# A change to a kernel

A Trainium2 kernel in raw Bass. Each change is traced through the code before it is run; then its result is given, and at the end why.

## The inputs

From the reference program:

~~~python
D_MODEL = 1024
BATCH = 1
SEQ = 1024
DEPTH = 1
CHUNK = 64
A_HEADS = 8
A_KV_HEADS = 2
A_HEAD_DIM = 64
A_GROUP = A_HEADS // A_KV_HEADS
A_WINDOW = 128
A_WIN_CHUNKS = A_WINDOW // CHUNK
A_KEYS = A_WIN_CHUNKS * CHUNK
B_HEADS = 4
B_HEAD_DIM = 128
CONV_WIDTH = 4
PEER_HEADS = 8
N_KEYS = 128
N_EXPERTS = N_KEYS * N_KEYS
PEER_QUERY_DIM = 256
PEER_TOPK = 16
PEER_TOKEN_BLOCK = 128
LN_EPS = 1e-5
NORM_EPS = 1e-6
DN_ALPHA = (2 * DEPTH) ** 0.25
DN_BETA = (8 * DEPTH) ** -0.25
A_Q_W = A_HEADS * A_HEAD_DIM
A_KV_W = A_KV_HEADS * A_HEAD_DIM
B_W = B_HEADS * B_HEAD_DIM
MIX_WIDTH = A_Q_W + B_W
IN_WIDTHS = (A_Q_W, A_KV_W, A_KV_W, 3 * B_W, B_W, B_HEADS, B_HEADS)
IN_PROJ_W = sum(IN_WIDTHS)
IN_SPLITS = tuple(int(s) for s in np.cumsum(IN_WIDTHS)[:-1])
kernel_name = 'hybrid_swa_gdn_peer_deepnorm'
_drawn_inputs = setup_inputs
def setup_inputs(seed: int = 0) -> dict:
    key = jax.random.key(seed)
    ks = jax.random.split(key, 20)
    f32 = jnp.float32
    L = DEPTH
    nrm = jax.random.normal
    x = nrm(ks[0], (BATCH, SEQ, D_MODEL), f32)
    ln_in_g = 1.0 + 0.02 * nrm(ks[1], (D_MODEL,), f32)
    ln_in_b = 0.02 * nrm(ks[2], (D_MODEL,), f32)
    col_scale = np.concatenate([np.ones(A_Q_W + A_KV_W), np.full(A_KV_W, DN_BETA),
                                np.ones(2 * B_W), np.full(B_W, DN_BETA),
                                np.ones(B_W + 2 * B_HEADS)]).astype(np.float32)
    w_in = nrm(ks[3], (L, D_MODEL, IN_PROJ_W), f32) * (D_MODEL ** -0.5) * jnp.asarray(col_scale)
    conv_w = nrm(ks[4], (L, CONV_WIDTH, 3 * B_W), f32) * (CONV_WIDTH ** -0.5)
    a_sinks = nrm(ks[5], (L, A_HEADS), f32)
    b_a_log = jnp.log(jax.random.uniform(ks[6], (L, B_HEADS), f32, minval=1.0, maxval=16.0))
    dt = jnp.exp(jax.random.uniform(ks[7], (L, B_HEADS), f32, minval=math.log(1e-3), maxval=math.log(1e-1)))
    b_dt_bias = dt + jnp.log(-jnp.expm1(-dt))
    b_norm_w = 1.0 + 0.02 * nrm(ks[8], (L, B_HEAD_DIM), f32)
    w_out = nrm(ks[9], (L, MIX_WIDTH, D_MODEL), f32) * (MIX_WIDTH ** -0.5) * DN_BETA
    ln1_g = 1.0 + 0.02 * nrm(ks[10], (L, D_MODEL), f32)
    ln1_b = 0.02 * nrm(ks[11], (L, D_MODEL), f32)
    w_query = nrm(ks[12], (L, D_MODEL, PEER_HEADS * PEER_QUERY_DIM), f32) * (D_MODEL ** -0.5)
    sub_keys = nrm(ks[13], (L, PEER_HEADS, 2, N_KEYS, PEER_QUERY_DIM // 2), f32) * ((PEER_QUERY_DIM // 2) ** -0.5)
    expert_u = nrm(ks[14], (L, N_EXPERTS, D_MODEL), f32) * (D_MODEL ** -0.5)
    expert_v = nrm(ks[15], (L, N_EXPERTS, D_MODEL), f32) * DN_BETA
    ln2_g = 1.0 + 0.02 * nrm(ks[16], (L, D_MODEL), f32)
    ln2_b = 0.02 * nrm(ks[17], (L, D_MODEL), f32)
    return {'x': x, 'ln_in_g': ln_in_g, 'ln_in_b': ln_in_b, 'w_in': w_in, 'conv_w': conv_w,
            'a_sinks': a_sinks, 'b_a_log': b_a_log, 'b_dt_bias': b_dt_bias, 'b_norm_w': b_norm_w,
            'w_out': w_out, 'ln1_g': ln1_g, 'ln1_b': ln1_b, 'w_query': w_query, 'sub_keys': sub_keys,
            'expert_u': expert_u, 'expert_v': expert_v, 'ln2_g': ln2_g, 'ln2_b': ln2_b}
def setup_inputs(seed=0):
    import zlib
    import numpy as np
    out = dict(_drawn_inputs(seed))
    spreads = {}
    factors = {'a_sinks': 4.608, 'b_norm_w': 3.216, 'ln2_g': 2.858, 'ln2_b': 2.874}
    for name, (base, spread) in spreads.items():
        noise = np.random.default_rng([zlib.crc32(name.encode()), seed]).standard_normal(out[name].shape)
        drawn = base * np.exp(spread * noise) if base else spread * noise
        out[name] = __import__('jax').numpy.asarray(drawn.astype(out[name].dtype))
    for name, factor in factors.items():
        out[name] = (out[name] * factor).astype(out[name].dtype)
    return out
~~~

## The kernel

This version passes the check below. Parts that the changes do not touch are left out, as marked.

~~~python
import concourse.bass as bass
from concourse import mybir
from contextlib import ExitStack
import numpy as np
P = 128
S = 1024
D = 1024
T = S // P
KD = D // P
CHUNK = 64
AH, AKV, AD = 8, 2, 64
BH, BD = 4, 128
TAPS = 4
PH, NK, TOPK = 8, 128, 16
SLOTS = PH * TOPK
# ... lines 16 to 24 left out
NU = 8
# ... lines 26 to 29 left out
USEG = 32
VSEG = 16
VECTOR_AT = [0, 2, 5, 8, 11, 14, 17, 19, 21, 23, 25, 27, 30, 31, 34, 36, 38, 40, 42, 43, 46, 48, 50] + [52] * 8 + [
    64, 65, 66, 67, 69, 70, 72, 73, 75, 76, 77, 78, 79, 80, 81, 82, 83, 85, 86]
# ... lines 34 to 44 stand in the diff
LATER = list(CONVS) + [c for c in range(NCHUNK) if c not in CONVS]
LOADS = list(range(NCHUNK)) + LATER
UNITS = [(c, c, 0) for c in range(NCHUNK)] + [(NCHUNK + i, c, p) for i, c in enumerate(LATER) for p in (1, 2)]
AHEAD = 2
# ... lines 49 to 59 left out
for _name, _n in (("ident", P), ("upto", P), ("after", P), ("decay_mask", P), ("ones", 1), ("chunk_of", 2),
# ... lines 61 to 64 left out
def pieces(table, half):
    return [n for n in range(NPIECE) if table[n] == half]
# ... lines 67 to 71 left out
def constant_table():
# ... lines 73 to 78 left out
    put("ident", np.eye(P, dtype=np.float32))
# ... lines 80 to 101 left out
def build(nc, consts, x, ln_in_g, ln_in_b, w_in, conv_w, a_sinks, b_a_log, b_dt_bias, b_norm_w, w_out,
# ... lines 103 to 106 left out
    with ctx:
# ... lines 108 to 110 left out
        def sem(name):
            return scope[0].enter_context(nc.semaphore(name))
        s_dve = sem("s_dve")
        s_act = sem("s_act")
# ... lines 115 to 119 left out
        ident = const("ident")
        nhalf = sb("nhalf", [P, 8])
        banks = [ctx.enter_context(nc.psum_tensor(f"bank{i}", [P, 1024], fp32)) for i in range(4)]
        proj_dram = nc.dram_tensor("proj_dram", (P, NPROJ, S), fp32).ap()
        h_dram = nc.dram_tensor("h_dram", (T, P, D), fp32).ap()
        ak_dram = nc.dram_tensor("ak_dram", (P, CHUNK + S), fp32).ap()
        gates = sb("gates", [P, 2, T, BH])
        wq = sb("wq", [P, KD, 2 * PH * P])
        s_wq = sem("s_wq")
        U = sb("U", [P, NU, D])
# ... lines 130 to 132 left out
        raw_keys = U[:, 6:8, :].rearrange("p a (i n) -> p (a i) n", n=P)
        wbuf = U[:, 0:4, :].rearrange("p b (k n) -> p b k n", n=P)
        ybuf = U[:, 4, 0:768].rearrange("p (b n) -> p b n", b=2)
# ... lines 136 to 193 left out
        def load_weights(act, load):
            for at, src in columns_of(load):
                act.dma_start(wbuf[:, load % 4, :, at:at + src.shape[2]], src).then_inc(p_w[load % 4], 16)
# ... lines 197 to 216 left out
        def act_first(act, v):
# ... lines 218 to 224 left out
            if c in CONVS:
                i = c - CONVS[0] + (TAPS - 1) * NCONV
                nc.scalar.activation(ybuf[:, u, 0:n], unit_ps[u][:, past:past + n], ACT.Copy,
                                     scale=cw[:, i:i + 1]).then_inc(p_tap0[u], 1)
# ... lines 229 to 231 left out
            if c < CONVS[0]:
                nc.scalar.copy(obuf[:, u, 0:n], unit_ps[u][:, 0:n]).then_inc(s_act, 1)
            else:
# ... lines 235 to 237 left out
                nc.scalar.activation(obuf[:, u, 0:n], ybuf[:, u, 0:n], ACT.Copy, scale=cw[:, NTAP:NTAP + 1]).then_inc(s_act, 1)
# ... lines 239 to 268 left out
        with nc.Block() as block:
            @block.sync
            def _(sp):
# ... lines 272 to 300 left out
            def _(pool):
# ... lines 302 to 311 left out
            def _(dve):
# ... lines 313 to 408 left out
            def _(pe):
# ... lines 410 to 448 left out
            def _(act):
# ... lines 450 to 456 left out
                def normalize(u):
                    act.wait_ge(s_stats[u], 1)
                    act.sem_inc(s_stats[u], -1)
                    nc.scalar.activation(xin[:, u, :], xin[:, u, :], ACT.Identity, bias=st[:, u, 15:16],
                                         scale=st[:, u, 14:15]).then_inc(s_norm[u], 1)
# ... lines 462 to 489 left out
                nc.scalar.activation(gt[:, 2, :], gt[:, 2, :], ACT.Exp, scale=-1.0).then_inc(s_act, 1)
# ... lines 491 to 503 left out
                for half in range(2):
                    act.wait_ge(s_keys_ps, 1)
                    act.sem_inc(s_keys_ps, -1)
                    nc.scalar.copy(turned_keys[:, 8 * half:8 * half + 8, :].rearrange("p a n -> p (a n)"),
                                   banks[1 - half][:, :]).then_inc(s_act, 1)
# ... lines 509 to 540 left out
        on = view(6656, BH, P)
# ... lines 542 to 561 left out
        pre = sb("pre", [P, D], c=b)
# ... lines 563 to 565 left out
        h1n = sb("h1n", [P, D], c=b)
        h1c = sb("h1c", [P, D], c=b)
# ... lines 568 to 573 left out
        egate = sb("egate", [P, SLOTS], c=b)
# ... lines 575 to 577 left out
        gl = sb("gl", [P, SLOTS], c=b)
        actT = sb("actT", [P, P], c=b)
        turned_query = V[:, 4, :].rearrange("p (b k n) -> p b k n", b=2, n=P)
        st2 = sb("st2", [P, 16], c=b)
        b0 = banks[0]
        g = [banks[1][:, 0:512], banks[1][:, 512:1024], banks[2][:, 0:512], banks[2][:, 512:1024]]
        acc_ps = banks[3]
# ... lines 585 to 590 left out
        MX, SE, DEN, RD = att[:, 0:8], att[:, 8:16], att[:, 16:24], att[:, 24:32]
# ... lines 592 to 672 left out
        g_u = [sem(f"g_u{k}") for k in range(NU)]
        g_v = [sem(f"g_v{k}") for k in range(NV)]
        g_ufree = [sem(f"g_ufree{k}") for k in range(NU // 2)]
# ... lines 676 to 679 left out
        g_dots = sem("g_dots")
        g_gelu = sem("g_gelu")
        g_w = sem("g_w")
        g_wT = sem("g_wT")
# ... lines 684 to 689 stand in the diff
        t_root_in = sem("t_root_in")
        t_root = sem("t_root")
        t_norm_in = sem("t_norm_in")
        t_normed = sem("t_normed")
        t_ln = sem("t_ln")
# ... lines 695 to 697 left out
        t_free = sem("t_free")
# ... lines 699 to 702 left out
        rows = bass.IndirectOffsetOnAxis
        def u_arrived(t, c):
            if isinstance(t, int) and t == 0:
                return 16 * (c // NU) + 16
            return (t * 16 + 4 + c // NU) * 16 + 16
# ... lines 708 to 713 left out
        with nc.Block() as block:
            @block.sync
            def _(sp):
# ... lines 717 to 727 left out
                def more_loads(t):
                    sp.wait_ge(b_pr_done, 1)
                    sp.sem_inc(b_pr_done, -1)
                    sp.dma_start(pre[:, :], h_dram[t]).then_inc(b_pre_in, 16)
# ... lines 732 to 737 left out
                    sp.dma_start(h1n[:, :], wo_v[KD - 1]).then_inc(b_wo_last, 16)
# ... lines 739 to 741 left out
                def store(t):
                    sp.wait_ge(t_out, 1)
                    sp.sem_inc(t_out, -1)
                    sp.dma_start(out[0, bass.ts(t, P), :], pre[:, :]).then_inc(t_stored, 16)
# ... lines 746 to 753 left out
                with sp.Fori(0, T - 3) as t:
# ... lines 755 to 758 left out
                for t in range(T - 3, T - 1):
                    store(t)
                    sp.sem_inc(t_free, 1)
                store(T - 1)
            @block.gpsimd
            def _(pool):
                def u_row(e, c):
                    if c % 2 == 0:
                        pool.wait_ge(g_ufree[c // 2 % (NU // 2)], 1)
                        pool.sem_inc(g_ufree[c // 2 % (NU // 2)], -1)
                    pool.indirect_dma_start(U[:, c % NU, :], None, expert_u[0],
                                            rows(ap=eidx[:, e, c:c + 1], axis=0)).then_inc(g_u[c % NU], 16)
                def v_row(e, c):
# ... lines 772 to 775 left out
                    pool.indirect_dma_start(V[:, c % NV, :], None, expert_v[0],
                                            rows(ap=eidxT[:, e, token:token + 1], axis=0)).then_inc(g_v[c % NV], 16)
                def v_wide(e, c):
# ... lines 779 to 786 left out
                    else:
# ... lines 788 to 790 left out
                        pool.indirect_dma_start(U[:, c % 16 - 8, :], None, expert_v[0], index).then_inc(g_u[c % 16 - 8], 16)
# ... lines 792 to 830 left out
            def _(pe):
# ... lines 832 to 902 left out
                def norm_rows(r, s_ready):
                    for i in range(2):
                        for c in range(KD):
                            j = (r + i) * KD + c
                            last = nc.tensor.matmul(banks[1 + i][:, c * P:(c + 1) * P],
                                                    ident[0:4 * KD, j:j + 1].to_broadcast([4 * KD, P]),
                                                    lnr[:, :], start=True, stop=True)
                    last.then_inc(s_ready, 1)
# ... lines 911 to 922 left out
                def route(i):
                    half, group = i % 2, i // 2
# ... lines 925 to 932 left out
                def piece(n, t, folded=True):
                    if n == 0:
# ... lines 935 to 942 left out
                        nc.tensor.matmul(g[3][:, 4:8], const("after"), gate, start=True, stop=True)
# ... lines 944 to 946 left out
                        nc.tensor.transpose(g[3][:, 128:256], raw[:, AV, :], ident).then_inc(b_tok_raw, 1)
                        scores(0)
                    elif n == 2:
# ... lines 950 to 960 left out
                        nc.tensor.matmul(g[3], ident, per_head(const("decay_mask")), start=False, stop=True).then_inc(b_arg, 1)
# ... lines 962 to 968 left out
                        nc.tensor.matmul(g[2], const("after"), bI, start=True, stop=True).then_inc(b_kk, 1)
# ... lines 970 to 987 left out
                    elif n == 10:
# ... lines 989 to 996 left out
                        for i in range(4):
                            last = nc.tensor.transpose(b0[:, 512 + i * P:512 + (i + 1) * P], ytok[:, i * P:(i + 1) * P], ident)
# ... lines 999 to 1015 left out
                    elif n == 16:
                        pe.wait_ge(b_on_ready, 1)
                        pe.sem_inc(b_on_ready, -1)
                        for i in range(4):
                            last = nc.tensor.transpose(g[1][:, i * P:(i + 1) * P], on[:, i, :], ident)
# ... lines 1021 to 1035 left out
                    elif n == 20:
                        pe.wait_ge(b_o_done, 1)
                        pe.sem_inc(b_o_done, -1)
                        norm_rows(0, b_rows_ps)
                    elif n == 22:
                        pe.wait_ge(b_h1, 1)
                        pe.sem_inc(b_h1, -1)
                        for k in range(KD):
                            last = nc.tensor.transpose(b0[:, k * P:(k + 1) * P], h1n[:, k * P:(k + 1) * P], ident)
# ... lines 1045 to 1064 left out
                    elif n == 48:
                        pe.wait_ge(b_fex, 1)
                        pe.sem_inc(b_fex, -1)
                        nc.tensor.transpose(b0[:, P:2 * P], flat(fex), ident).then_inc(b_fexT, 1)
# ... lines 1069 to 1071 left out
                def turn_query(u):
                    hp, half = u // 2, u % 2
                    for i in range(4):
                        last = nc.tensor.transpose(acc_ps[:, i * P:(i + 1) * P], wq[:, 4 * half + i, hp * P:(hp + 1) * P], ident)
                    last.then_inc(w_x, 1)
                def fold(u):
# ... lines 1078 to 1080 left out
                        turn_query(u + 1)
                    pe.wait_ge(w_yfree, 1)
                    pe.sem_inc(w_yfree, -1)
                    for i in range(4):
# ... lines 1085 to 1100 stand in the diff
                        pe.sem_inc(g_zb[i // 4 % 2], -1)
                    in_u = wide and i % 4 >= 2
                    buf = [(U[:, 4 * (i % 2) + j, :] if in_u else V[:, 4 * (i % 2) + j, :]) for j in range(4)]
                    for j in range(4):
                        c = 4 * i + j
                        pe.wait_ge(g_u[c % NU] if in_u else g_v[c % NV], wide_arrived(t, c) if wide else v_arrived(t, c))
                    for n in range(2):
                        for j in range(4):
                            last = nc.tensor.matmul(acc_ps[NSTEP * j:NSTEP * j + NSTEP, 512 * n:512 * n + 512],
# ... lines 1110 to 1116 left out
                    if i == NSTEP - 1:
# ... lines 1118 to 1122 left out
                        pe.sem_inc(g_accps, 1)
# ... lines 1124 to 1126 left out
                        last.then_inc(g_vfree[i % 2], 1)
                def boundary_rows():
                    pe.wait_ge(t_lnfree, 1)
                    pe.sem_inc(t_lnfree, -1)
# ... lines 1131 to 1147 stand in the diff
                for n in range(NPIECE):
                    piece(n, 0, False)
                    for v in units_beside(n):
                        pe_unit(pe, v)
# ... lines 1152 to 1157 left out
                for s in range(USEG):
                    at(TENSOR_AT, 2 * s, 1)
                    at(TENSOR_AT, 2 * s + 1, 1)
# ... lines 1161 to 1170 left out
                for s in range(VSEG):
                    weighted(0, s, True)
                    at(TENSOR_AT, 2 * (USEG + s), 1)
                    at(TENSOR_AT, 2 * (USEG + s) + 1, 1)
                for s in range(USEG):
                    at(TENSOR_ALL, 2 * s, 2)
                    at(TENSOR_ALL, 2 * s + 1, 2)
# ... lines 1178 to 1185 stand in the diff
                    weighted(T - 1, i, True)
                boundary_rows()
                norm_rows(2, t_ln)
                boundary_rows()
            @block.scalar
            def _(act):
                def probs(hh):
                    act.wait_ge(b_sc_s, 1)
                    act.sem_inc(b_sc_s, -1)
                    for i in range(4):
                        h = 4 * hh + i
                        nc.scalar.activation(pr[:, i, CHUNK:CHUNK + 192], sc[:, i, :], ACT.Exp, bias=MX[:, h:h + 1],
                                             scale=float(AD) ** -0.5, accum_out=DEN[:, h:h + 1]).then_inc(s_act, 1)
# ... lines 1199 to 1205 left out
                def turned():
                    act.wait_ge(b_prT_ps, 1)
                    act.sem_inc(b_prT_ps, -1)
                    nc.scalar.copy(flat(prT), b0[:, :]).then_inc(b_prT_done, 1)
                def level():
                    act.wait_ge(b_lvP, 1)
                    act.sem_inc(b_lvP, -1)
                    nc.scalar.copy(flat(Pm), g[0]).then_inc(b_lvPs, 1)
                def piece(n, t, folded=True):
                    if n == 0:
# ... lines 1216 to 1219 left out
                        nc.scalar.copy(vtok[:, 0, :], g[3][:, 128:256]).then_inc(s_act, 1)
# ... lines 1221 to 1228 left out
                    elif n == 2:
                        act.wait_ge(b_tokT, 1)
                        act.sem_inc(b_tokT, -1)
                        nc.scalar.copy(flat(qk_ch[:, 0:8, :]), banks[1][:, :]).then_inc(s_act, 1)
                        nc.scalar.copy(flat(qk_ch[:, 8:12, :]), g[2]).then_inc(s_act, 1)
# ... lines 1234 to 1248 left out
                    elif n == 10:
# ... lines 1250 to 1253 left out
                        nc.scalar.copy(flat(wk), banks[1][:, :]).then_inc(b_wk_done, 1)
                        act.wait_ge(b_yaT_ps, 1)
                        act.sem_inc(b_yaT_ps, -1)
                        nc.scalar.copy(flat(yT[:, 0:4, :]), b0[:, 512:1024]).then_inc(b_yT_a, 1)
# ... lines 1258 to 1269 left out
                    elif n == 21:
                        act.wait_ge(b_norm_in, 1)
                        act.sem_inc(b_norm_in, -1)
                        nc.scalar.activation(pre[:, :], pre[:, :], ACT.Identity, bias=stb[:, 15:16], scale=stb[:, 14:15]).then_inc(b_normed, 1)
                    elif n == 22:
                        act.wait_ge(b_h1T_ps, 1)
                        act.sem_inc(b_h1T_ps, -1)
                        nc.scalar.copy(flat(h1T), b0[:, :]).then_inc(b_h1T, 1)
                    elif n == 26 and not folded:
                        act.wait_ge(b_q_ps, 1)
                        act.sem_inc(b_q_ps, -1)
                        nc.scalar.copy(flat(qT[:, 0:8, :]), banks[1][:, :]).then_inc(b_qT_a, 1)
                    elif n == 30 and not folded:
                        act.wait_ge(b_q_ps, 1)
                        act.sem_inc(b_q_ps, -1)
                        nc.scalar.copy(flat(qT[:, 8:16, :]), banks[2][:, :]).then_inc(b_qT, 1)
# ... lines 1286 to 1289 left out
                def fold_in(u):
                    act.wait_ge(w_x, 1)
                    act.sem_inc(w_x, -1)
                    nc.scalar.copy(turned_query[:, u % 2, :, :].rearrange("p k n -> p (k n)"), acc_ps[:, 0:512]).then_inc(w_xc, 1)
                def fold_out(u):
                    hp, half = u // 2, u % 2
                    act.wait_ge(w_y, 1)
                    act.sem_inc(w_y, -1)
                    nc.scalar.copy(wq[:, 4 * half:4 * half + 4, hp * P:(hp + 1) * P],
                                   acc_ps[:, 512:1024].rearrange("p (k n) -> p k n", n=P)).then_inc(w_yfree, 1)
                columns = actT[:, :].rearrange("p (j q s) -> p q s j", j=4, s=4)
                def fill(q):
# ... lines 1302 to 1312 stand in the diff
                    act.wait_ge(s_act, 1)
                    act.sem_inc(s_act, -1)
                    fill(0)
                    fill(1)
                def root():
                    act.wait_ge(t_root_in, 1)
                    act.sem_inc(t_root_in, -1)
                    nc.scalar.activation(st2[:, 14:15], st2[:, 14:15], ACT.Sqrt).then_inc(t_root, 1)
                def norm():
                    act.wait_ge(t_norm_in, 1)
                    act.sem_inc(t_norm_in, -1)
                    nc.scalar.activation(pre[:, :], pre[:, :], ACT.Identity, bias=st2[:, 15:16], scale=st2[:, 14:15]).then_inc(t_normed, 1)
# ... lines 1325 to 1335 stand in the diff
                            at(SCALAR_ALL, 2 * s + 1, t + 1)
                        if 4 <= s <= 24 and s % 4 == 0:
                            fill(1 + s // 4)
                act.sem_inc(g_zfree, 2)
                for v in units_beside(-1):
                    act_first(act, v)
                for n in range(NPIECE):
# ... lines 1343 to 1347 left out
                    if n == 47:
# ... lines 1349 to 1352 left out
                        for k in range(NU // 2):
                            act.sem_inc(g_ufree[k], 1)
                for s in range(USEG):
                    at(SCALAR_AT, 2 * s, 1)
                    at(SCALAR_AT, 2 * s + 1, 1)
# ... lines 1358 to 1360 left out
                            if u > 0:
                                fold_out(u - 1)
                    elif s == FOLD_SLOT + 4 * PH // FOLDS:
# ... lines 1364 to 1370 stand in the diff
                    at(SCALAR_AT, 2 * (USEG + s), 1)
                    at(SCALAR_AT, 2 * (USEG + s) + 1, 1)
                for s in range(USEG):
                    at(SCALAR_ALL, 2 * s, 2)
                    at(SCALAR_ALL, 2 * s + 1, 2)
# ... lines 1376 to 1388 stand in the diff
            def _(dve):
                def soften(hh):
                    dve.wait_ge(b_sc_ps, 1)
                    dve.sem_inc(b_sc_ps, -1)
                    for i in range(4):
                        nc.vector.scalar_tensor_tensor(sc[:, i, :], const("dist"), -float(AD) ** 0.5 * 2.0 ** -(4 * hh + i + 1),
                                                       b0[:, 256 * i:256 * i + 192], ALU.mult, ALU.add).then_inc(s_dve, 1)
# ... lines 1396 to 1404 left out
                    nc.vector.tensor_scalar(mx, mx, -float(AD) ** -0.5, None, ALU.mult).then_inc(s_dve, 1)
# ... lines 1406 to 1415 left out
                def divide(hh):
# ... lines 1417 to 1427 left out
                    nc.vector.tensor_tensor(ytok[:, 256 * hh:256 * hh + 256].rearrange("p (h d) -> p h d", d=AD),
                                            b0[:, 0:256].rearrange("p (h d) -> p h d", d=AD), bc3(r, AD), ALU.mult).then_inc(s_dve, 1)
                    dve.wait_ge(s_dve, 1)
                    dve.sem_inc(s_dve, -1)
                def mask(l):
                    nc.vector.tensor_tensor(ML[:, l % 2, :, :], MT, per_head(const("level")[:, l * P:(l + 1) * P]), ALU.mult).then_inc(s_dve, 1)
# ... lines 1434 to 1436 left out
                def grow(l):
                    if l == 0:
                        dve.wait_ge(b_lvP0, 1)
                        dve.sem_inc(b_lvP0, -1)
                        nc.vector.tensor_tensor(X, per_head(ident), heads(g[0]), ALU.subtract).then_inc(s_dve, 1)
                        nc.vector.tensor_tensor(XT, per_head(ident), ML[:, 0, :, :], ALU.subtract).then_inc(s_dve, 1)
# ... lines 1443 to 1459 left out
                def new_state(c):
                    nc.vector.tensor_tensor(St[:, :, :], St[:, :, :], bc3(e_last[:, 4 * c:4 * c + 4]), ALU.mult).then_inc(s_dve, 1)
# ... lines 1462 to 1466 left out
                def statistics(x, st, s_root_in):
                    for half in range(2):
                        nc.vector.bn_stats(st[:, 6 * half:6 * half + 6], x[:, 512 * half:512 * half + 512]).then_inc(s_dve, 1)
                    dve.wait_ge(s_dve, 2)
                    dve.sem_inc(s_dve, -2)
                    nc.vector.bn_aggr(st[:, 12:14], st[:, 0:12]).then_inc(s_dve, 1)
                    dve.wait_ge(s_dve, 1)
                    dve.sem_inc(s_dve, -1)
                    nc.vector.tensor_scalar(st[:, 14:15], st[:, 13:14], LN_EPS, None, ALU.add).then_inc(s_dve, 1)
                    dve.wait_ge(s_dve, 1)
                    dve.sem_inc(s_dve, -1)
                    dve.sem_inc(s_root_in, 1)
                def norm_factors(st, s_root, s_norm_in):
                    dve.wait_ge(s_root, 1)
                    dve.sem_inc(s_root, -1)
                    nc.vector.reciprocal(st[:, 14:15], st[:, 14:15]).then_inc(s_dve, 1)
                    dve.wait_ge(s_dve, 1)
                    dve.sem_inc(s_dve, -1)
                    nc.vector.tensor_scalar(st[:, 15:16], st[:, 12:13], st[:, 14:15], -1.0, ALU.mult, ALU.mult).then_inc(s_dve, 1)
                    dve.wait_ge(s_dve, 1)
                    dve.sem_inc(s_dve, -1)
                    dve.sem_inc(s_norm_in, 1)
# ... lines 1489 to 1495 left out
                def piece(n, t):
                    beta = gates[:, 1, t, :]
                    if n == 0:
                        nc.vector.tensor_tensor(gU, per_head(const("upto")), bc3(gates[:, 0, t, :]), ALU.mult).then_inc(s_dve, 1)
                        nc.vector.tensor_tensor(bI, per_head(ident), bc3(beta), ALU.mult).then_inc(s_dve, 1)
                        nc.vector.tensor_scalar(NG4, gates[:, 0, t, :], -1.0, None, ALU.mult).then_inc(s_dve, 1)
# ... lines 1502 to 1518 left out
                    elif n == 2:
# ... lines 1520 to 1526 left out
                        nc.vector.tensor_scalar(CO[:, 0, :], RS[:, 0:4], float(BD) ** -0.5, None, ALU.mult).then_inc(s_dve, 1)
                        nc.vector.tensor_copy(CO[:, 2, :], RS[:, 4:8]).then_inc(s_dve, 1)
                        nc.vector.tensor_tensor(CO[:, 3, :], RS[:, 4:8], e_rest, ALU.mult).then_inc(s_dve, 1)
                        nc.vector.tensor_tensor(CO[:, 4, :], RS[:, 4:8], e_gc, ALU.mult).then_inc(s_dve, 1)
                        dve.wait_ge(s_dve, 4)
                        dve.sem_inc(s_dve, -4)
                        nc.vector.tensor_tensor(CO[:, 1, :], CO[:, 0, :], e_gc, ALU.mult).then_inc(s_dve, 1)
                        nc.vector.tensor_tensor(CO[:, 4, :], CO[:, 4, :], beta, ALU.mult).then_inc(s_dve, 1)
                        dve.wait_ge(s_dve, 2)
                        dve.sem_inc(s_dve, -2)
                        for dst, src, i in ((qk_tok[:, 0:4, :], g[0], 0), (qk_tok[:, 4:8, :], g[0], 1), (qk_tok[:, 8:12, :], g[1], 2),
                                            (kdec, g[1], 3), (kbe, g[1], 4)):
                            nc.vector.tensor_tensor(dst, heads(src), bc3(CO[:, i, :]), ALU.mult).then_inc(s_dve, 1)
                        nc.vector.tensor_tensor(vb, heads(g[2]), bc3(beta), ALU.mult).then_inc(s_dve, 1)
# ... lines 1541 to 1543 left out
                    elif n == 4:
# ... lines 1545 to 1551 left out
                        nc.vector.tensor_tensor(MT, DT, heads(g[2]), ALU.mult).then_inc(s_dve, 1)
                        dve.wait_ge(s_dve, 1)
                        dve.sem_inc(s_dve, -1)
                        nc.vector.tensor_tensor(MT, MT, heads(g[0]), ALU.mult).then_inc(s_dve, 1)
                        dve.wait_ge(s_dve, 1)
                        dve.sem_inc(s_dve, -1)
                        nc.vector.tensor_tensor(intraT, DT, heads(g[1]), ALU.mult).then_inc(s_dve, 1)
# ... lines 1559 to 1593 left out
                    elif n == 15:
# ... lines 1595 to 1599 left out
                        nc.vector.tensor_scalar(SO, SO, 1.0 / BD, NORM_EPS, ALU.mult, ALU.add).then_inc(s_dve, 1)
# ... lines 1601 to 1603 left out
                    elif n == 16:
# ... lines 1605 to 1609 left out
                        nc.vector.tensor_tensor(on, heads(g[3]), bc3(SO), ALU.mult).then_inc(b_on_ready, 1)
                    elif n == 17:
                        dve.wait_ge(b_onT_ps, 1)
                        dve.sem_inc(b_onT_ps, -1)
                        nc.vector.tensor_tensor(yT[:, 4:8, :], zt, heads(g[1]), ALU.mult).then_inc(s_dve, 1)
# ... lines 1615 to 1619 left out
                    elif n == 20:
# ... lines 1621 to 1624 left out
                        nc.vector.scalar_tensor_tensor(pre[:, :], pre[:, :], ALPHA, b0[:, :], ALU.mult, ALU.add).then_inc(s_dve, 1)
# ... lines 1626 to 1630 left out
                    elif n == 22:
# ... lines 1632 to 1635 left out
                        nc.vector.tensor_tensor(pre[:, :], pre[:, :], banks[1][:, :], ALU.mult).then_inc(s_dve, 1)
                        dve.wait_ge(s_dve, 1)
                        dve.sem_inc(s_dve, -1)
                        nc.vector.tensor_tensor(h1n[:, :], pre[:, :], banks[2][:, :], ALU.add).then_inc(s_dve, 1)
# ... lines 1640 to 1642 left out
                    elif n in (31, 33):
# ... lines 1644 to 1649 left out
                        half = (n - 31) // 2
# ... lines 1651 to 1669 left out
                    elif n == 37:
# ... lines 1671 to 1673 left out
                        nc.vector.tensor_scalar(ftop[:, :, 0, :], ftop[:, :, 0, :], float(NK), None, ALU.mult).then_inc(s_dve, 1)
# ... lines 1675 to 1677 left out
                        for dst, src in ((cand, tv), (cid, ftop)):
                            for i0, i1, w, at in PAIR_ROWS:
                                o = dst[:, :, at:at + (i1 - i0) * w].rearrange("p h (i j) -> p h i j", j=w)
# ... lines 1681 to 1710 left out
                    elif 40 <= n <= 47:
                        for h in range(n - 40, n - 39):
# ... lines 1713 to 1716 left out
                            nc.vector.tensor_tensor(eq, eq, cid[:, h, :].unsqueeze(1).to_broadcast([P, TOPK, NCAND]), ALU.mult).then_inc(s_dve, 1)
# ... lines 1718 to 1724 left out
                    elif n == 48:
# ... lines 1726 to 1736 left out
                        nc.vector.tensor_tensor(egate_n[:, :].rearrange("p (h k) -> p h k", h=PH), best,
                                                den[:, 1, :].unsqueeze(2).to_broadcast([P, PH, TOPK]), ALU.mult).then_inc(s_dve, 1)
                        dve.wait_ge(s_dve, 1)
                        dve.sem_inc(s_dve, -1)
                    elif n == 49:
                        dve.wait_ge(b_fexT, 1)
                        dve.sem_inc(b_fexT, -1)
                        nc.vector.tensor_copy(eidxT_n[:, :], b0[:, P:2 * P]).then_inc(s_dve, 1)
                        dve.wait_ge(s_dve, 1)
# ... lines 1746 to 1766 stand in the diff
                    dve.sem_inc(s_dve, -1)
                    dve.sem_inc(b_h1n_free, 1)
                def next_gates():
# ... lines 1770 to 1789 stand in the diff
                    dve.wait_ge(t_ln, 1)
                    dve.sem_inc(t_ln, -1)
                    nc.vector.tensor_tensor(pre[:, :], pre[:, :], banks[1][:, :], ALU.mult).then_inc(s_dve, 1)
                    dve.wait_ge(s_dve, 1)
                    dve.sem_inc(s_dve, -1)
                    nc.vector.tensor_tensor(pre[:, :], pre[:, :], banks[2][:, :], ALU.add).then_inc(s_dve, 1)
                    dve.wait_ge(s_dve, 1)
                    dve.sem_inc(s_dve, -1)
                    dve.sem_inc(t_lnfree, 1)
                    dve.sem_inc(t_out, 1)
# ... lines 1800 to 1819 stand in the diff
                dve.sem_inc(w_yfree, 1)
                dve.sem_inc(g_accfree, 1)
                dve.sem_inc(g_indexfree, 1)
                dve.wait_ge(b_load, 80)
                nc.vector.tensor_scalar(sink[:, 1, :], sink[:, 0, :], float(AD) ** 0.5, None, ALU.mult).then_inc(s_dve, 1)
# ... lines 1825 to 1832 left out
                next_rows()
                next_gates()
                for s in range(USEG):
                    dot(0, 4 * s)
                    dot(0, 4 * s + 1)
                    at(VECTOR_AT, 2 * s, 1)
# ... lines 1839 to 1845 stand in the diff
                for s in range(USEG):
                    dot(1, 4 * s)
                    dot(1, 4 * s + 1)
                    at(VECTOR_ALL, 2 * s, 2)
                    dot(1, 4 * s + 2)
# ... lines 1851 to 1868 stand in the diff
def kernel(**inputs):
    import numpy as _np
    import concourse.bacc as _bacc
# ... lines 1872 to 1885 left out
~~~

## The check

Each version is built for the chip and then run in the instruction-level simulator with its race detector on. The run must end, and the outputs must be finite and agree with the reference within bounds. A version can fail by a data race, a semaphore race, a deadlock, NaN or inf, wrong values, a read of memory that it has not written, or a refusal by the build. The simulator fills memory that was never written with NaN and refuses most reads of bytes that still belong to an earlier tile.

## Change 1, to the kernel above

~~~diff
--- before.py
+++ after.py
@@ -34,11 +34,12 @@
 TENSOR_AT = [0, 2, 5, 8, 11, 14, 17, 19, 21, 23, 25, 27, 30, 31, 33, 36, 39, 40, 42, 43, 46, 48, 50,
              51, 52, 53, 54, 55, 56, 57, 58] + VECTOR_AT[31:49] + [88]
 SCALAR_AT = [1, 2, 6, 8, 11, 14, 17, 19, 21, 23, 25, 27, 30, 31, 34, 37, 38, 40, 42, 43, 46, 48, 50] + VECTOR_AT[23:]
-VECTOR_ALL = [6, 7, 9, 10, 11, 13, 14, 16, 17, 19, 20, 22, 23, 25, 26, 27, 29, 30, 31, 32, 33, 35, 36] + [38] * 8 + [
+VECTOR_ALL = [8, 9, 10, 11, 13, 14, 16, 17, 18, 20, 21, 22, 23, 25, 26, 27, 29, 30, 31, 32, 33, 35, 36] + [38] * 8 + [
     43, 44, 46, 47, 48, 49, 50, 51, 52, 53, 54, 55, 56, 57, 58, 59, 60, 61, 62]
 TENSOR_ALL = VECTOR_ALL[0:23] + [37, 38, 38, 39, 39, 40, 40, 41] + VECTOR_ALL[31:49] + [63]
 SCALAR_ALL = VECTOR_ALL
 FOLD_SLOT, FOLDS = 1, 2
+SUM_AT, ROWS_AT = 4, 6
 CONVS = range(6, 18)
 NCHUNK = 22
 PARTS = [(0, 256), (256, 384), (640, 384)]
@@ -684,6 +685,7 @@
         g_seed = sem("g_seed")
         g_accps = sem("g_accps")
         g_accfree = sem("g_accfree")
+        g_drained = sem("g_drained")
         g_tile = sem("g_tile")
         g_indexfree = sem("g_indexfree")
         s_pe = sem("s_pe")
@@ -1085,16 +1087,18 @@
                         last = nc.tensor.matmul(acc_ps[:, 512 + i * P:512 + (i + 1) * P], turned_query[:, u % 2, i, :],
                                                 turned_keys[:, u // 2, :], start=True, stop=True)
                     last.then_inc(w_y, 1)
+                def turn_gates():
+                    pe.wait_ge(g_w, 1)
+                    pe.sem_inc(g_w, -1)
+                    nc.tensor.transpose(b0[:, 0:P], gl[:, :], ident).then_inc(g_wT, 1)
                 def seed():
+                    turn_gates()
                     pe.wait_ge(g_accfree, 1)
                     pe.sem_inc(g_accfree, -1)
                     for n in range(2):
                         last = nc.tensor.matmul(acc_ps[:, 512 * n:512 * n + 512], const("ident_a"), h1c[:, 512 * n:512 * n + 512],
                                                 start=True, stop=False, skip_group_check=True)
                     last.then_inc(g_seed, 1)
-                    pe.wait_ge(g_w, 1)
-                    pe.sem_inc(g_w, -1)
-                    nc.tensor.transpose(b0[:, 0:P], gl[:, :], ident).then_inc(g_wT, 1)
                 def weighted(t, i, wide=False):
                     if i % 4 == 0:
                         pe.wait_ge(g_zb[i // 4 % 2], 1)
@@ -1131,17 +1135,17 @@
                 def at(table, half, t):
                     for n in pieces(table, half):
                         piece(n, t)
-                def segment(t, ahead, behind):
+                def segment(t, ahead):
                     seed()
-                    if behind:
-                        norm_rows(2, t_ln)
                     for s in range(USEG):
-                        if s == 3 and behind:
+                        if s == 4:
                             boundary_rows()
                         if ahead:
                             at(TENSOR_ALL, 2 * s, t + 1)
                             at(TENSOR_ALL, 2 * s + 1, t + 1)
                         weighted(t - 1, s)
+                        if s == 0:
+                            norm_rows(2, t_ln)
                 pe.wait_ge(b_load, 80)
                 for v in units_beside(-1):
                     pe_unit(pe, v)
@@ -1178,8 +1182,8 @@
                     if s % 2:
                         weighted(0, NSTEP // 2 + s // 2)
                 with pe.Fori(0, T - 3) as t:
-                    segment(t + 2, True, True)
-                segment(T - 1, False, True)
+                    segment(t + 2, True)
+                segment(T - 1, False)
                 seed()
                 norm_rows(2, t_ln)
                 for i in range(NSTEP):
@@ -1302,11 +1306,19 @@
                     act.wait_ge(g_zfree, 1)
                     act.sem_inc(g_zfree, -1)
                     nc.scalar.copy(Zb[:, q % 2, :, :, NSTEP - 1], columns[:, q, :, :]).then_inc(g_zb[q % 2], 1)
-                def weights():
+                def drain():
+                    act.wait_ge(g_accps, 1)
+                    act.sem_inc(g_accps, -1)
+                    nc.scalar.copy(pre[:, :], acc_ps[:, :]).then_inc(g_drained, 1)
+                    act.wait_ge(g_drained, 1)
+                    act.sem_inc(g_accfree, 1)
+                def weights(behind=True):
                     act.wait_ge(g_dots, 1)
                     act.sem_inc(g_dots, -1)
                     act.sem_inc(g_ufree[NU // 2 - 1], 1)
                     nc.scalar.activation(gl[:, :], dots[:, :], ACT.Gelu).then_inc(g_gelu, 1)
+                    if behind:
+                        drain()
                     act.wait_ge(g_wT, 1)
                     act.sem_inc(g_wT, -1)
                     nc.scalar.copy(actT[:, :], b0[:, 0:P]).then_inc(s_act, 1)
@@ -1325,11 +1337,10 @@
                 def at(table, half, t):
                     for n in pieces(table, half):
                         piece(n, t)
-                def segment(t, ahead, behind):
+                def segment(t, ahead):
                     weights()
-                    if behind:
-                        root()
-                        norm()
+                    root()
+                    norm()
                     for s in range(USEG):
                         if ahead:
                             at(SCALAR_ALL, 2 * s, t + 1)
@@ -1364,7 +1375,7 @@
                         fold_out(4 * PH - 1)
                 act.wait_ge(g_zero, 1)
                 act.sem_inc(g_zero, -1)
-                weights()
+                weights(False)
                 for s in range(VSEG):
                     if s in (4, 8, 12):
                         fill(1 + s // 4)
@@ -1376,13 +1387,18 @@
                     if s in (1, 9, 17):
                         fill(5 + s // 8)
                 with act.Fori(0, T - 3) as t:
-                    segment(t + 2, True, True)
-                segment(T - 1, False, True)
+                    segment(t + 2, True)
+                segment(T - 1, False)
+                act.wait_ge(t_free, 1)
+                act.sem_inc(t_free, -1)
                 weights()
                 root()
                 norm()
                 for q in range(2, 8):
                     fill(q)
+                act.wait_ge(t_free, 1)
+                act.sem_inc(t_free, -1)
+                drain()
                 root()
                 norm()
             @block.vector
@@ -1746,21 +1762,18 @@
                         dve.sem_inc(s_dve, -1)
                         dve.sem_inc(g_tile, 1)
                         dve.sem_inc(b_fexT_read, 1)
-                def dot(t, c):
+                def dot(t, c, rows=h1c[:, :]):
                     dve.wait_ge(g_u[c % NU], u_arrived(t, c))
-                    ins = nc.vector.tensor_tensor_reduce(out=U[:, c % NU, :], in0=U[:, c % NU, :], in1=h1c[:, :], scale=1.0,
+                    ins = nc.vector.tensor_tensor_reduce(out=U[:, c % NU, :], in0=U[:, c % NU, :], in1=rows, scale=1.0,
                                                          scalar=0.0, op0=ALU.mult, op1=ALU.add, accum_out=dots[:, c:c + 1])
                     if c == SLOTS - 1:
                         ins.then_inc(g_dots, 1)
                     elif c % 2:
                         ins.then_inc(g_ufree[c // 2 % (NU // 2)], 1)
-                def finish_sum():
-                    dve.wait_ge(g_accps, 1)
-                    dve.sem_inc(g_accps, -1)
-                    nc.vector.tensor_copy(pre[:, :], acc_ps[:, :]).then_inc(s_dve, 1)
-                    dve.wait_ge(s_dve, 1)
-                    dve.sem_inc(s_dve, -1)
-                    dve.sem_inc(g_accfree, 1)
+                def statistics_of_sum():
+                    dve.wait_ge(g_drained, 1)
+                    dve.sem_inc(g_drained, -1)
+                    statistics(pre, st2, t_root_in)
                 def next_rows():
                     nc.vector.tensor_copy(h1c[:, :], h1n[:, :]).then_inc(s_dve, 1)
                     dve.wait_ge(s_dve, 1)
@@ -1770,20 +1783,16 @@
                     nc.vector.tensor_copy(egate[:, :], egate_n[:, :]).then_inc(s_dve, 1)
                     dve.wait_ge(s_dve, 1)
                     dve.sem_inc(s_dve, -1)
-                def boundary(behind, more):
-                    if behind:
-                        finish_sum()
+                def scale_gates():
                     dve.wait_ge(g_gelu, 1)
                     dve.sem_inc(g_gelu, -1)
-                    nc.vector.tensor_tensor(gl[:, :], gl[:, :], egate[:, :], ALU.mult).then_inc(g_w, 1)
-                    if behind:
-                        statistics(pre, st2, t_root_in)
-                    if more:
-                        dve.wait_ge(g_seed, 1)
-                        dve.sem_inc(g_seed, -1)
-                        next_rows()
-                    if behind:
-                        norm_factors(st2, t_root, t_norm_in)
+                    nc.vector.tensor_tensor(gl[:, :], gl[:, :], egate[:, :], ALU.mult).then_inc(s_dve, 1)
+                    dve.wait_ge(s_dve, 1)
+                    dve.sem_inc(s_dve, -1)
+                    dve.sem_inc(g_w, 1)
+                def seeded():
+                    dve.wait_ge(g_seed, 1)
+                    dve.sem_inc(g_seed, -1)
                 def norm():
                     dve.wait_ge(t_normed, 1)
                     dve.sem_inc(t_normed, -1)
@@ -1800,20 +1809,24 @@
                 def at(table, half, t):
                     for n in pieces(table, half):
                         piece(n, t)
-                def segment(t, ahead, behind):
-                    boundary(behind, True)
+                def segment(t, ahead):
+                    scale_gates()
                     next_gates()
-                    for s in range(USEG):
-                        dot(t, 4 * s)
-                        dot(t, 4 * s + 1)
-                        if s == 1 and behind:
+                    for half in range(2 * USEG):
+                        rows = h1n[:, :] if half <= ROWS_AT else h1c[:, :]
+                        dot(t, 2 * half, rows)
+                        dot(t, 2 * half + 1, rows)
+                        if half == SUM_AT:
+                            statistics_of_sum()
+                        elif half == SUM_AT + 1:
+                            norm_factors(st2, t_root, t_norm_in)
+                        elif half == ROWS_AT:
+                            seeded()
+                            next_rows()
+                        elif half == ROWS_AT + 1:
                             norm()
                         if ahead:
-                            at(VECTOR_ALL, 2 * s, t + 1)
-                        dot(t, 4 * s + 2)
-                        dot(t, 4 * s + 3)
-                        if ahead:
-                            at(VECTOR_ALL, 2 * s + 1, t + 1)
+                            at(VECTOR_ALL, half, t + 1)
                 dve.sem_inc(b_raw_free, 1)
                 dve.sem_inc(b_pr_free, 3)
                 dve.sem_inc(b_h1n_free, 1)
@@ -1839,7 +1852,9 @@
                     dot(0, 4 * s + 2)
                     dot(0, 4 * s + 3)
                     at(VECTOR_AT, 2 * s + 1, 1)
-                boundary(False, True)
+                scale_gates()
+                seeded()
+                next_rows()
                 for half in range(2 * USEG, 2 * (USEG + VSEG)):
                     at(VECTOR_AT, half, 1)
                 next_gates()
@@ -1851,18 +1866,13 @@
                     dot(1, 4 * s + 3)
                     at(VECTOR_ALL, 2 * s + 1, 2)
                 with dve.Fori(0, T - 3) as t:
-                    segment(t + 2, True, True)
-                segment(T - 1, False, True)
-                dve.wait_ge(t_free, 1)
-                dve.sem_inc(t_free, -1)
-                boundary(True, False)
-                norm()
-                dve.wait_ge(t_free, 1)
-                dve.sem_inc(t_free, -1)
-                finish_sum()
-                statistics(pre, st2, t_root_in)
-                norm_factors(st2, t_root, t_norm_in)
-                norm()
+                    segment(t + 2, True)
+                segment(T - 1, False)
+                scale_gates()
+                for _ in range(2):
+                    statistics_of_sum()
+                    norm_factors(st2, t_root, t_norm_in)
+                    norm()
         b.close()
 _INS = ['x', 'ln_in_g', 'ln_in_b', 'w_in', 'conv_w', 'a_sinks', 'b_a_log', 'b_dt_bias', 'b_norm_w', 'w_out',
         'ln1_g', 'ln1_b', 'w_query', 'sub_keys', 'expert_u', 'expert_v', 'ln2_g', 'ln2_b']
~~~

### Trace

1. Hunks in order.
- Tables: `VECTOR_ALL` now starts at half 8 instead of 6. `SUM_AT, ROWS_AT = 4, 6` are new.
- `g_drained` is a new semaphore.
- PE `seed()` now runs `turn_gates()` (reads `gl`, writes `b0[:, 0:P]`, uses `g_w`/`g_wT`) before the seed matmuls into `acc_ps`.
- PE `segment`: `norm_rows(2, t_ln)` moves behind `weighted(t - 1, 0)`, and `boundary_rows()` moves to s == 4.
- ACT: new `drain()` copies `acc_ps` to `pre` and uses `g_accps`, `g_drained`, `g_accfree`. `weights(behind)` calls it. The tail takes over both `t_free` waits.
- DVE: `dot` takes a `rows` operand, `h1n` for halves 0 to 6. `finish_sum` is gone. `statistics_of_sum`, `scale_gates` and `seeded` are new, and the segment and the tail are rebuilt.

2. Shapes and legality of `drain()`. `acc_ps` is `banks[3]`, [P, 1024] fp32 in PSUM. `pre` is [P, D] in SBUF. ScalarE may read PSUM and write SBUF, so the operands are legal. `gl` and `h1n` are both full-width SBUF tiles that DVE already used.

3. Is `acc_ps` complete at the drain? PE raises `g_accps` at `i == NSTEP - 1`, and ACT takes it with `act.wait_ge(g_accps, 1)` and a decrement on its own queue. The DVE consumer of `g_accps` is deleted, so only one consumer remains. The lines between 1118 and 1122 are left out, but the passing code handed the same semaphore to `finish_sum`.

4. Does the next seed wait for the drain? `seed()` does `pe.wait_ge(g_accfree, 1)`. ACT raises `g_accfree` only behind `act.wait_ge(g_drained, 1)`, provided that this wait is met. The first seed uses the initial `dve.sem_inc(g_accfree, 1)`, which matches `weights(False)`. Seeds are tile 0, tile 1 (segment 2), ..., tile 6 (segment 7), tile 7 (tail): 8 in all. Credits are 1 initial plus 8 drains (segments 2 to 7 give 6, the tail gives 2), so 9, with one left at the end. The counts are enough.

5. Who waits on `g_drained`? The increment is `nc.scalar.copy(pre[:, :], acc_ps[:, :]).then_inc(g_drained, 1)`. There are two waiters:
- ACT: `act.wait_ge(g_drained, 1)`, followed by `act.sem_inc(g_accfree, 1)` and no decrement of `g_drained`.
- DVE: `dve.wait_ge(g_drained, 1)` and then `dve.sem_inc(g_drained, -1)`.
One increment of 1 serves two waits on two engines, and one of them lowers it. Is DVE's decrement ordered behind ACT's wait?

6. Tail, first round. DVE runs `scale_gates()`: it waits on `g_gelu`, multiplies, raises `g_w`, and goes straight to `statistics_of_sum()`. `g_gelu` comes from the Gelu activation, which ACT issues before `drain()`. So DVE can be parked on `g_drained` while ACT's copy is still running. At the copy's completion the value goes 0 to 1. DVE may pass and write -1, giving 0, before ACT's sequencer has sampled the value. ACT would then wait for a value of 1. The engines have independent instruction streams ordered only by semaphores, as the Trainium skill's architecture page says. Nothing printed orders the decrement behind the ACT wait: the first thing ACT raises after its wait is `g_accfree`, consumed by PE's `seed()`, and DVE's next dependence on that chain would be `seeded()`, which the tail does not call.

7. Tail, second round. The second `statistics_of_sum()` follows `norm()` on DVE. ACT waits on `t_free`, calls `drain()` and parks on `g_drained`. DVE is already parked on `g_drained` after it has raised `t_out`. The same pair is again unordered, and here DVE has no other work in between.

8. Segments t = 2, a middle t = 4, and 7. DVE does halves 0 to 4 (dots 0 to 9) and then takes `g_drained`. Do dots 8 and 9 depend on anything behind ACT's wait? U has `NU = 8` rows, so rows 8 and 9 need `g_ufree[0]`, raised by dot 1 on DVE itself. The gpsimd loop that interleaves U and V rows is left out, so it could add an indirect order through `g_vfree`. `seeded()` comes only at half 6, after the decrement at half 4. Whatever holds here, steps 6 and 7 have no dots between, so the tail is unordered on every schedule.

9. What would happen if ACT lost the race? It would sit at `act.wait_ge(g_drained, 1)`. In a segment or in the tail's first round `g_accfree` would not be raised by it, `g_wT` would not be taken and the kernel would stop. In a simulator where both waiters wake together ACT may well pass, so the hang is only possible, while the lack of order is there on every run and concerns a decrement against another engine's wait.

10. `pre` against earlier users. ACT overwrites `pre` after `act.wait_ge(g_dots, 1)`. The last dot of the tile follows every DVE piece that touches `pre`. In the tail the store of tile 5 is covered by the first `act.wait_ge(t_free, 1)`, the store of tile 6 by the second. This part closes.

11. `h1n` as dot rows. Halves 0 to 6 read `h1n`; `b_h1n_free` is raised in `next_rows()` after the copy has completed, behind those dots in DVE's strict FIFO. Pieces start at half 8. `h1n` holds tile t when segment t begins, because piece 22 of the previous segment wrote it, and `next_rows()` at half 6 waits for `g_seed`, so PE's seed reads the older `h1c` first. The values agree.

12. Banks 1 and 2. `norm_rows(2, t_ln)` follows `weighted` 0. DVE reads them in `norm()` at half 7, and PE's `boundary_rows()` at s == 4 waits `t_lnfree` before any piece (first half is 8). ACT's `norm()` waits on `t_norm_in` from half 5, which needs no ACT work after `root()`. PE's weighted 0 to 3 need only fill 0, issued in `weights()`. No cycle shows.

13. Weighing. Data values, space and the new order of gates appear sound. The fault is `g_drained`: two engines wait for the same level, and DVE's -1 is not ordered with ACT's wait, certain in the tail and probable already in the first looped segment. The race detector is expected to report this as a semaphore race. A hang is the weaker alternative, should the detector miss it and ACT lose. The forecast is a semaphore race.

Verdict before the run: it fails with a semaphore race (chance of passing: 10 in 100).

### Result

The version failed with a semaphore race.

~~~text
SemaphoreRace: DVE (I-13583) decrements semaphore 141:g_drained from 1 to 0 and is not ordered after Activation (I-10757)'s wait for it >= 1, which this update can make false again: on hardware the wait may pass before that, after it, or never.
~~~

## Trying a fix

Steps 5 to 7 found this. The DVE (I-13583) takes `g_drained` from 1 to 0, unordered after the Activation wait (I-10757) for >= 1. The repair must give ACT's completion wait its own semaphore, `s_act`, and leave `g_drained` with DVE as only waiter.

~~~diff
--- before.py
+++ after.py
@@ -1310,6 +1310,8 @@
                     act.wait_ge(g_accps, 1)
                     act.sem_inc(g_accps, -1)
-                    nc.scalar.copy(pre[:, :], acc_ps[:, :]).then_inc(g_drained, 1)
-                    act.wait_ge(g_drained, 1)
+                    nc.scalar.copy(pre[:, :], acc_ps[:, :]).then_inc(s_act, 1)
+                    act.wait_ge(s_act, 1)
+                    act.sem_inc(s_act, -1)
+                    act.sem_inc(g_drained, 1)
                     act.sem_inc(g_accfree, 1)
                 def weights(behind=True):
~~~

ACT waits for its copy on `s_act`, lowers it, then raises `g_drained` once for DVE and `g_accfree` once for PE. Each level has one waiter, and both increments follow the completed copy, so `pre` is readable and `acc_ps` may be overwritten. The counts stay as they were. The patch needs `s_act` at 0 on entry, which `weights()` already assumes for its later wait. A second fault in the reordered schedule, hidden so far, is the larger risk. Chance of passing: 87 in 100.

The patched version passed the check.

The pass bears out that the wait and the decrement that shared `g_drained` were the fault, and shows no second fault in this check; the patched version was not run on a chip. The try says that the repair must give ACT's wait another semaphore, which is too strong: ordering DVE's decrement after ACT's wait would also meet the rule. Nor is `s_act` a semaphore for this wait alone, since other ACT instructions use it. That it stands at 0 on entry rests partly on lines that are left out. The patch cures the fault: DVE's -1 can no longer falsify a wait of ACT. It keeps the whole change; DVE is now released after ACT's wait on `s_act` instead of directly by the copy's completion. No other printed place needs the repair.

## Why change 1 failed

The rule, that a decrement must be ordered after every wait it can make false, is stated by the message. The Trainium skill's architecture page supports it: engines run in parallel and synchronize only through semaphores.

Before the change `finish_sum()` kept copy, wait and decrement on DVE, in program order on `s_dve`. A chip could be harmed: if ACT misses the 1, `g_accfree` is never raised there, and ACT stalls. Not run.

The trace in hindsight. The forecast of a semaphore race was right. Step 5 decided it by listing two waiters on one increment, and steps 6 and 7, which hold, showed that the tail lacks the order.

The recount agrees: segments 2 to 7 give 6 drains and the tail 2, so 8 against 8 DVE decrements of `g_drained`. `g_accfree` gets 1 + 8 = 9 for 8 seeds. Halves 0 to 4 are dots 0 to 9.

Step 8 left the segments open because the gpsimd loop is not printed, and the message does not settle which site was met. Step 3 leaned on left-out lines for `g_accps`. The patched version keeps the moved gates, rows and tail order and passes, which settles steps 10 to 12 for this check only. Step 9's hang was not run.

To carry over. When a change moves a producer to another engine and it both waits for its own completion and signals a consumer, check whether the two waits share one semaphore which the consumer lowers. If they do, and the consumer's decrement can make the producer's wait false, ordering that decrement after the producer's wait or giving the two waits separate semaphores meets the rule. List every waiter of each new semaphore beside each decrement.
